# A change to a kernel

A Trainium2 kernel in raw Bass. Each change is traced through the code before it is run; then its result is given, and at the end why.

## The inputs

From the reference program:

~~~python
D_MODEL = 1024
BATCH = 1
SEQ = 512
DEPTH = 1
CHUNK = 64
MIX_WIDTH = D_MODEL
HEAD_DIM = 64
ATTN_WIDTH = MIX_WIDTH // 2
RWKV_WIDTH = MIX_WIDTH - ATTN_WIDTH
ATTN_Q_HEADS = ATTN_WIDTH // HEAD_DIM
ATTN_KV_HEADS = 2
ATTN_GROUP = ATTN_Q_HEADS // ATTN_KV_HEADS
WINDOW = 128
WINDOW_CHUNKS = WINDOW // CHUNK
ROPE_THETA = 10000.0
RWKV_HEADS = RWKV_WIDTH // HEAD_DIM
RWKV_N = HEAD_DIM
D_DECAY_LORA = 32
D_AAA_LORA = 32
D_GATE_LORA = 96
D_FF = 2816
NORM_EPS = 1e-5
RWKV_GN_EPS = 64e-5
MASK_VALUE = -1e30
Q_COLS = ATTN_Q_HEADS * HEAD_DIM
KV_COLS = ATTN_KV_HEADS * HEAD_DIM
ATTN_COLS = Q_COLS + 2 * KV_COLS
RWKV_R_END = RWKV_WIDTH
RWKV_K_END = 2 * RWKV_WIDTH
RWKV_V_END = 3 * RWKV_WIDTH
RWKV_W_END = RWKV_V_END + D_DECAY_LORA
RWKV_A_END = RWKV_W_END + D_AAA_LORA
RWKV_COLS = RWKV_A_END + D_GATE_LORA
IN_COLS = ATTN_COLS + RWKV_COLS
kernel_name = "hymba_swa_sink_rwkv7_macaron"
~~~

The reference program's inputs, by name, type and shape:

~~~text
x: float32 [1, 512, 1024]
ffn1_norm: float32 [1024]
ffn1_w_gate: float32 [1024, 2816]
ffn1_w_up: float32 [1024, 2816]
ffn1_w_down: float32 [2816, 1024]
mix_norm: float32 [1024]
w_in: float32 [1024, 2464]
attn_sinks: float32 [8]
rwkv_shift_mu: float32 [1696]
rwkv_w0: float32 [512]
rwkv_w2: float32 [32, 512]
rwkv_a0: float32 [512]
rwkv_a2: float32 [32, 512]
rwkv_g2: float32 [96, 512]
rwkv_k_k: float32 [512]
rwkv_k_a: float32 [512]
rwkv_r_k: float32 [8, 64]
rwkv_ln_w: float32 [512]
rwkv_ln_b: float32 [512]
w_out: float32 [1024, 1024]
ffn2_norm: float32 [1024]
ffn2_w_gate: float32 [1024, 2816]
ffn2_w_up: float32 [1024, 2816]
ffn2_w_down: float32 [2816, 1024]
final_norm: float32 [1024]
~~~

## The kernel

This version passes the check below. Parts that the changes do not touch are left out, as marked.

~~~python
from contextlib import ExitStack
import numpy as np
import concourse.bass as bass
from concourse import mybir
P = 128
D = 1024
T = 512
FF = 2816
HD = 64
NH = 8
KD = D // P
KF = FF // P
CH = 64
NC = T // CH
NP = 4
BLK = 16
NB = CH // BLK
IN_TILES = 20
UP_UNIT = KD * P
DOWN_UNIT = KF // 2 * P
NORM_EPS = 1e-5
GN_EPS = 64e-5
KAPPA = float(np.exp(-0.5))
SCALE = HD ** -0.5
NEG = -1e30
ALU = mybir.AluOpType
ACT = mybir.ActivationFunctionType
AX_X = mybir.AxisListType.X
F32 = mybir.dt.float32
F32R = mybir.dt.float32r
LORA, KT, RT, VT, AK, AV, QT = 0, 2, 6, 10, 14, 15, 16
G0, LW0, A0, KK0, D0, E0, BON0, X0 = 20, 24, 28, 32, 36, 40, 44, 48
ARENA = 52
# ... lines 34 to 38 left out
RSW = G0 + 2
# ... lines 40 to 42 left out
GATE_BANK = [4, 5, 6, 7]
CHUNKS = [2, 3, 4, 5, 6, 7, 0, 1]
SWAP_Q = [G0, G0 + 1, G0 + 3, G0]
PARAMS = {}
# ... lines 47 to 51 left out
NPARAM = _at
CONST = {}
# ... lines 54 to 58 left out
NCONST = _at
PHASES = [("up1", 2 * KF, UP_UNIT), ("down1", 2 * KD, DOWN_UNIT), ("win", IN_TILES, UP_UNIT),
          ("wout", KD, UP_UNIT), ("up2", 2 * KF, UP_UNIT), ("down2", 2 * KD, DOWN_UNIT)]
FIRST_UNIT = {}
# ... lines 63 to 66 left out
NRAW = 4
NHL = 2
RESID = {1: 0, 2: 2 * KD, 3: 3 * KD}
GAIN = ("g1", "gm", "g2")
def constants():
    c = np.zeros((P, NCONST), np.float32)
    def put(name, v):
        c[:, CONST[name][0]:CONST[name][0] + CONST[name][1]] = v
# ... lines 75 to 93 left out
def head_selection():
    return (np.arange(NH)[:, None] == np.arange(NH * HD)[None, :] // HD).astype(np.float32)
def build(nc, xT, w, params, sinks, w2, a2, g2, const, selection, blocks_dram, inv_dram, invt_dram, out):
    ctx = ExitStack()
    with ctx:
        def keep(name, shape, dt=F32):
            return ctx.enter_context(nc.sbuf_tensor(name, shape, dt))
        def sem(name):
            return ctx.enter_context(nc.semaphore(name))
# ... lines 103 to 107 left out
        def overlay(*layouts):
            made = []
            for n, layout in enumerate(layouts):
                scope = ExitStack()
                made += [(ctx if n == len(layouts) - 1 else scope).enter_context(nc.sbuf_tensor(*t)) for t in layout]
                if n < len(layouts) - 1:
                    scope.close()
            return made
# ... lines 116 to 126 left out
        ps = [ctx.enter_context(nc.psum_tensor(f"ps{i}", [P, T], F32)) for i in range(8)]
        def C(name, rows=P):
            a, n = CONST[name]
            return cst[0:rows, a:a + n]
        def par_col(name, i, lo=0, hi=P):
            return par[lo:hi, PARAMS[name][0] + i:PARAMS[name][0] + i + 1]
        def par_at(name, i):
            a, n = PARAMS[name]
            return par[:, a:a + n][:, i:i + 1] if isinstance(i, int) else par[:, bass.ds(i + a, 1)]
        def par_all(name):
            a, n = PARAMS[name]
            return par[:, a:a + n]
        def tiles(first, n=4):
            return arena[:, first:first + n, :]
        def by_chunk(first):
            return tiles(first).rearrange("q p (n c) -> q p n c", c=CH)
        AR = armain[:, 0:8, :].rearrange("q a b -> q (a b)").rearrange("q (p n c) -> q p n c", p=NP, n=NC)
        BK = armain[:, 8:16, :].rearrange("q a b -> q (a b)").rearrange("q (p n c) -> q p n c", p=NP, n=NC)
        OFF = side[:, 7:11, :].rearrange("q a b -> q (a b)").rearrange("q (m c) -> q m c", c=CH)
        QQ = side[:, 3:7, :].rearrange("q a b -> q (a b)").rearrange("q (m c) -> q m c", c=CH)
        UV = armain[:, 8:16, :].rearrange("q a b -> q (a b)").rearrange("q (n p c) -> q n p c", n=NC, p=NP)
        MM = tiles(M0, 16).rearrange("q a b -> q (a b)").rearrange("q (n e p c) -> q n e p c", n=NC, e=2, p=NP)
        BT = tiles(BT0, 8).rearrange("q a b -> q (a b)").rearrange("q (n p c) -> q n p c", n=NC, p=NP)
        def mats(first):
            return tiles(first).rearrange("q a b -> q (a b)").rearrange("q (m c) -> q m c", c=CH)
        AT = mats(LW0)
        TT = mats(TT0)
        DI, DIT = mats(DI0), mats(DIT0)
        Y = tiles(DI0)
        SC = side[:, 0:3, :].rearrange("q a b -> q (a b)").rearrange("q (h k) -> q h k", h=NH)
        PT1 = side[:, 3:5, :].rearrange("q a b -> q (a b)").rearrange("q (h k) -> q h k", h=NH)
        PT0 = side[:, 5:7, :].rearrange("q a b -> q (a b)").rearrange("q (h k) -> q h k", h=NH)
        AB = arena[:, X0, :].rearrange("q (e s t) -> q e s t", e=2, s=BLK)
        TB = arena[:, X0 + 1, :].rearrange("q (e t j) -> q e t j", e=2, t=BLK)
        TBT = arena[:, X0 + 2, :].rearrange("q (e j t) -> q e j t", e=2, j=BLK)
        PROD = arena[:, X0 + 3, :]
        RS = side[:, 7, 0:256].rearrange("q (p c) -> q p c", p=NP)
        ST = side[:, 8, :].rearrange("q (b p c) -> q b p c", b=2, p=NP)
        VA = arena[:, LORA + 1, :].rearrange("q (i c) -> q i c", c=P)
        VB = arena[:, AV, :].rearrange("q (i c) -> q i c", c=P)
        HALF = small[:, 0:32].rearrange("q (p n) -> q p n", p=NP)
        FAC = small[:, 32:64].rearrange("q (p n) -> q p n", p=NP)
        MX, NMX, DEN, ESK = (small[:, 64 + 8 * i:72 + 8 * i] for i in range(4))
        OMKA = small[:, 96:100]
        SINK = small[:, 104:112]
        KS, KR, KX = (small[:, 112 + 32 * i:144 + 32 * i] for i in range(3))
        MS, NR, NX = (small[:, 208 + 4 * i:212 + 4 * i] for i in range(3))
        GN_SQ = armain[:, 0:4, :]
        GD = arena[0:96, LORA, :]
        WD = arena[96:128, LORA, :]
        AD = arena[0:32, LORA + 1, :]
# ... lines 178 to 240 left out
        inv_out, inv_in = sem("inv_out"), sem("inv_in")
        s_done, s_kept = sem("s_done"), sem("s_kept")
        mx_ready = sem("mx_ready")
        e_ready = sem("e_ready")
        p_ready = sem("p_ready")
        pt_done = sem("pt_done")
        pt0_done = sem("pt0_done")
        pt_act, pt_dve = sem("pt_act"), sem("pt_dve")
        o_done, o_kept = sem("o_done"), sem("o_kept")
        off_ready = sem("off_ready")
# ... lines 251 to 253 left out
        g2_in = sem("g2_in")
        g_done, g_kept = sem("g_done"), sem("g_kept")
        r_done, r_kept = sem("r_done"), sem("r_kept")
        u_done, u_dve, u_act = sem("u_done"), sem("u_dve"), sem("u_act")
# ... lines 258 to 265 left out
        mix_lo_done = sem("mix_lo_done")
        def ge(eng, s, v):
            if not (isinstance(v, int) and v <= 0):
                eng.wait_ge(s, v)
        def units(name):
            return FIRST_UNIT[name], dict((n, k) for n, k, _ in PHASES)[name] // NRAW
        block = ctx.enter_context(nc.Block())
        @block.sync
        def _(sp):
            sp.dma_start(par[:, :], params).then_inc(par_ready, 16)
            def load(name, i, j):
                n = dict((a, c) for a, _, c in PHASES)[name]
                ge(sp, lo_done, FIRST_UNIT[name] + NRAW * i + j + 1 - NRAW)
                sp.dma_start(raw[:, j, 0:n], w[name][NRAW * i + j]).then_inc(raw_ready[j], 16)
            def load_all(name, first=0):
                with sp.Fori(first, units(name)[1]) as i:
                    for j in range(NRAW):
                        load(name, i, j)
# ... lines 284 to 315 left out
            def swap(n, src, dst):
                for a in range(4):
                    b = a ^ 1
                    sp.dma_start(arena[32 * a:32 * a + 32, dst, :],
                                 arena[32 * b:32 * b + 32, src, :]).then_inc(swap_in[n], 16)
# ... lines 321 to 354 left out
        def _(pool):
            own = [0]
            def link(ins):
                own[0] += 1
                ins.then_inc(rope_own, 1)
                pool.wait_ge(rope_own, own[0])
            def diff(t):
                pool.wait_ge(proj, t + 1)
                ge(pool, shifted, t - 1)
                d, p = arena[:, DIFF0 + t % 2, :], arena[:, t, :]
                link(nc.gpsimd.tensor_tensor(d[:, 1:T], p[:, 0:T - 1], p[:, 1:T], ALU.subtract))
                nc.gpsimd.tensor_scalar(d[:, 0:1], p[:, 0:1], -1.0, None, ALU.mult).then_inc(diffed, 1)
# ... lines 367 to 398 left out
            pool.wait_ge(z_kept, 12)
            pool.wait_ge(g_kept, 4)
            for c in range(4):
                ins = nc.gpsimd.tensor_scalar(arena[:, BON0 + c, :], arena[:, BON0 + c, :], par_col("ln_b", c), None, ALU.add)
# ... lines 403 to 408 left out
        def _(act):
            A = nc.scalar
            def split(name, i, j):
                n = dict((a, c) for a, _, c in PHASES)[name]
                u = FIRST_UNIT[name] + NRAW * i + j
                act.wait_ge(raw_ready[j], 16 * (FIRST_UNIT[name] // NRAW + i + 1))
                ge(act, w_used, u + 1 - NHL)
                A.activation(w_hi[:, j % NHL, 0:n], raw[:, j, 0:n], ACT.Copy).then_inc(hi_done, 1)
            def silu(fbase, f, slot):
                act.wait_ge(gate_done, fbase + f + 1)
                A.activation(sil[:, slot, :], sil[:, slot, :], ACT.Silu).then_inc(silu_done, 1)
            def hid_high(fbase, f, slot):
                act.wait_ge(hid_done, fbase + f + 1)
                A.activation(hid_hi[:, f, :], tmp[:, slot, :], ACT.Copy).then_inc(hid_hi_done, 1)
            def square(n, d, slot):
                if n == 0:
                    act.wait_ge(x_ready[d], 16)
                else:
                    act.wait_ge(resid_done, RESID[n] + d + 1)
                ge(act, acc_done, KD * n + d - 1)
                if n < 3:
                    A.activation(h_hi[:, d, :], x[:, d, :], ACT.Copy, scale=par_at(GAIN[n], d)).then_inc(h_hi_done, 1)
                first = isinstance(d, int) and d == 0
                A.activation(acc[:, :] if first else sil[:, slot, :], x[:, d, :], ACT.Square).then_inc(sq_done, 1)
            def root(n):
                act.wait_ge(ms_done, n + 1)
                A.activation(NR, MS, ACT.Sqrt).then_inc(ms_root, 1)
            def krt_copy(n, bank, dst):
                act.wait_ge(krt_done, n + 1)
                A.activation(arena[0:NH, dst, :], bank[0:NH, :], ACT.Copy).then_inc(krt_kept, 1)
            def ffn(n, up, down, fbase):
                def up_body(i):
                    first = isinstance(i, int) and i == 0
                    split(up, i, 0)
                    if first:
                        if n == 2:
                            square(2, KD - 2, 0)
                            square(2, KD - 1, 1)
                    else:
                        silu(fbase, 2 * i - 1, 1)
                    split(up, i, 1)
                    if first:
                        root(n)
                    else:
                        hid_high(fbase, 2 * i - 1, 1)
                    split(up, i, 2)
# ... lines 455 to 457 left out
                def down_body(i):
# ... lines 459 to 463 left out
                    if first:
                        hid_high(fbase, KF - 1, 1)
                    else:
                        square(n + 1, 2 * i - 1, 1)
                    split(down, i, 2)
# ... lines 469 to 506 left out
                    act.wait_ge(cum_ready, 1)
                    A.activation(tiles(E0), tiles(D0), ACT.Exp, scale=KAPPA).then_inc(exps, 1)
                    A.activation(tiles(LW0), tiles(LW0), ACT.Exp, scale=-KAPPA).then_inc(exps, 1)
                if t == 12:
                    A.activation(tiles(D0), tiles(D0), ACT.Exp, scale=-KAPPA).then_inc(exps, 1)
                    A.activation(FAC[:, :, 0:NC - 1], FAC[:, :, 0:NC - 1], ACT.Exp, scale=-KAPPA).then_inc(exps, 1)
            act.wait_ge(w_used, FIRST_UNIT["wout"])
            act.wait_ge(early_b, 1)
            act.wait_ge(early_a, 1)
            for half in range(2):
                ns = slice(NC // 2 * half, NC // 2 * (half + 1))
                A.activation(BK[:, :, ns, 0:CH], by_chunk(A0)[:, :, ns], ACT.Copy).then_inc(ops_act, 1)
                A.activation(AR[:, :, ns, 0:CH], by_chunk(KK0)[:, :, ns], ACT.Copy).then_inc(ops_act, 1)
            act.wait_ge(vt_done, 2)
            act.wait_ge(roped, 1)
            A.activation(VA[:, :, :], ps[0][:, :].rearrange("q (i c) -> q i c", c=P), ACT.Copy).then_inc(vt_kept, 1)
            A.activation(VB[0:CH, 0:3, :], ps[1][0:CH, 0:3 * P].rearrange("q (i c) -> q i c", c=P),
                         ACT.Copy).then_inc(vt_kept, 1)
            act.wait_ge(ops_dve, 4)
            act.wait_ge(rk_ready, 4)
            for m, n in enumerate(CHUNKS):
                act.wait_ge(bt_done, m + 1)
                A.activation(BT[:, n, :, :], ps[4 + m % 4][:, :].rearrange("q (p c) -> q p c", p=NP), ACT.Copy).then_inc(bt_kept, 1)
            act.wait_ge(mm_done, NC)
            for n in range(NC):
                act.wait_ge(v_done, n + 1)
                A.activation(UV[CH:P, n, :, :], ps[6 + n % 2][0:CH, :].rearrange("q (p c) -> q p c", p=NP),
                             ACT.Copy).then_inc(v_kept, 1)
            def gate_copy(c):
                act.wait_ge(g_done, c + 1)
                A.activation(arena[:, G0 + c, :], ps[GATE_BANK[c]][:, :], ACT.Copy).then_inc(g_kept, 1)
            def pt_copy(m):
                i, e = m // 2, m % 2
                act.wait_ge(pt_done, m + 1)
                A.activation(PT1[:, 4 * e:4 * e + 4, :], ps[5][:, :].rearrange("q (h c) -> q h c", h=4),
                             ACT.Copy).then_inc(pt_act, 1)
            def o_copy(m):
                i, e = m // 2, m % 2
                act.wait_ge(o_done, m + 1)
                r = CH * e
                A.activation(arena[r:r + CH, QT:QT + 4, P * i:P * i + P],
                             ps[7][r:r + CH, :].rearrange("q (p c) -> q p c", p=NP), ACT.Copy).then_inc(o_kept, 1)
            for n in range(NC):
                i, e = n // 2, n % 2
                k0 = CH if i == 0 else 0
                if n == 0:
                    act.wait_ge(tt_kept, 12)
                    gate_copy(0)
                    gate_copy(1)
                act.wait_ge(u_done, n + 1)
                A.activation(UV[0:CH, n, :, CH:P], ps[2][0:CH, 0:NP * CH].rearrange("q (p c) -> q p c", p=NP),
                             ACT.Copy).then_inc(u_act, 1)
                if n == 0:
                    gate_copy(2)
                    gate_copy(3)
                if n:
                    pt_copy(n - 1)
                    o_copy(n - 1)
                act.wait_ge(mx_ready, 2 * n + 2)
                for h in range(4 * e, 4 * e + 4):
                    A.activation(SC[:, h, k0:192], SC[:, h, k0:192], ACT.Exp, bias=NMX[:, h:h + 1],
                                 accum_out=DEN[:, h:h + 1])
                A.activation(ESK[:, 4 * e:4 * e + 4], ESK[:, 4 * e:4 * e + 4], ACT.Exp).then_inc(e_ready, 1)
                act.wait_ge(y_done, n + 1)
                A.activation(Y[:, :, CH * n:CH * n + CH], ps[4][:, 0:NP * CH].rearrange("q (p c) -> q p c", p=NP),
                             ACT.Copy).then_inc(y_kept, 1)
            pt_copy(NC - 1)
            act.wait_ge(pt0_done, NC - 2)
            split("wout", 0, 0)
            o_copy(NC - 1)
            def mix_high(k):
                src = arena[:, QT + k, :] if k < 4 else arena[:, DI0 + k - 4, :]
                A.activation(mix_hi[:, k, :], src, ACT.Copy).then_inc(mix_hi_done, 1)
            act.wait_ge(y_done, NC)
            act.wait_ge(o_kept, NC)
            for k in range(4):
                mix_high(k)
            split("wout", 0, 1)
            act.wait_ge(gn_kept, 4)
            A.activation(GN_SQ, Y, ACT.Square).then_inc(gn_sq, 1)
            act.wait_ge(ks_ready, 2)
            A.activation(KR, KS, ACT.Sqrt).then_inc(ks_root, 1)
            split("wout", 0, 2)
            krt_copy(1, ps[3], KRT1)
            split("wout", 0, 3)
            for k in range(4, KD):
                act.wait_ge(mix_ready, k - 3)
                mix_high(k)
            split("wout", 1, 0)
            for j in range(1, NRAW):
                split("wout", 1, j)
                square(2, 2 * j - 2, 0)
                square(2, 2 * j - 1, 1)
            ffn(2, "up2", "down2", KF)
            square(3, KD - 1, 1)
            root(3)
        @block.vector
        def _(dve):
            V = nc.vector
            own = [0]
            def link(ins):
                own[0] += 1
                ins.then_inc(dve_own, 1)
                dve.wait_ge(dve_own, own[0])
            def low(name, i, j):
                n = dict((a, c) for a, _, c in PHASES)[name]
                dve.wait_ge(hi_done, FIRST_UNIT[name] + NRAW * i + j + 1)
                V.tensor_tensor(w_lo[:, j % NHL, 0:n], raw[:, j, 0:n], w_hi[:, j % NHL, 0:n].bitcast(F32),
                                ALU.subtract).then_inc(lo_done, 1)
            def hidden(fbase, f, slot):
                dve.wait_ge(w_used, FIRST_UNIT["up1" if fbase == 0 else "up2"] + 2 * f + 2)
                ge(dve, hid_lo_done, fbase + f - 1)
                V.tensor_tensor(tmp[:, slot, :], ps[2 * slot + 1][:, :], rs[:, :], ALU.mult).then_inc(up_done, 1)
                dve.wait_ge(up_done, fbase + f + 1)
                dve.wait_ge(silu_done, fbase + f + 1)
                V.tensor_tensor(tmp[:, slot, :], tmp[:, slot, :], sil[:, slot, :], ALU.mult).then_inc(hid_done, 1)
            def gate(fbase, f, slot):
                dve.wait_ge(w_used, FIRST_UNIT["up1" if fbase == 0 else "up2"] + 2 * f + 1)
                ge(dve, hid_done, fbase + f - 1)
                V.tensor_tensor(sil[:, slot, :], ps[2 * slot][:, :], rs[:, :], ALU.mult).then_inc(gate_done, 1)
            def hid_low(fbase, f, slot):
                dve.wait_ge(hid_hi_done, fbase + f + 1)
                V.tensor_tensor(hid_lo[:, f, :], tmp[:, slot, :], hid_hi[:, f, :].bitcast(F32),
                                ALU.subtract).then_inc(hid_lo_done, 1)
            def residual(name, used, d, bank, scale):
                dve.wait_ge(w_used, FIRST_UNIT[name] + used)
                V.scalar_tensor_tensor(x[:, d, :], ps[bank][:, :], scale, x[:, d, :], ALU.mult, ALU.add).then_inc(resid_done, 1)
            def add_square(n, d, slot):
                dve.wait_ge(sq_done, KD * n + d + 1)
                if isinstance(d, int) and d == 0:
                    V.tensor_copy(small[:, 100:101], acc[:, 0:1]).then_inc(acc_done, 1)
                else:
                    dve.wait_ge(acc_done, KD * n + d)
                    V.tensor_tensor(acc[:, :], acc[:, :], sil[:, slot, :], ALU.add).then_inc(acc_done, 1)
            def inverse_root(y, xx, t, done):
                link(V.reciprocal(y, y))
                link(V.tensor_tensor(t, xx, y, ALU.mult))
                link(V.scalar_tensor_tensor(t, t, -0.5, y, ALU.mult, ALU.mult))
                V.scalar_tensor_tensor(y, t, 1.5, y, ALU.add, ALU.mult).then_inc(done, 1)
            def norm(n):
                dve.wait_ge(sum_done, n + 1)
                V.tensor_scalar(MS, ps[7][:, 0:T // P], 1.0 / D, NORM_EPS, ALU.mult, ALU.add).then_inc(ms_done, 1)
                dve.wait_ge(ms_done, n + 1)
                dve.wait_ge(ms_root, n + 1)
                inverse_root(NR, MS, NX, root_done)
            def factor(n, dst):
                dve.wait_ge(factor_done, n + 1)
                link(V.tensor_copy(dst, ps[7][:, :]))
            def h_low(n, d):
                dve.wait_ge(h_hi_done, KD * n + d + 1)
                V.scalar_tensor_tensor(h_lo[:, d, :], x[:, d, :], par_at(GAIN[n], d), h_hi[:, d, :].bitcast(F32),
                                       ALU.mult, ALU.subtract).then_inc(h_lo_done, 1)
            def wout_residual(u):
                for e in range(2):
                    residual("wout", u + 1, 2 * (u % NRAW) + e, 4 + 2 * (u % 2) + e, 1.0)
                if u >= NRAW:
                    for e in range(2):
                        h_low(2, 2 * (u - NRAW) + e)
                        add_square(2, 2 * (u - NRAW) + e, e)
            def ffn(n, up, down, fbase):
                def up_body(i):
                    first = isinstance(i, int) and i == 0
                    low(up, i, 0)
                    if first:
                        if n == 2:
                            wout_residual(KD - 1)
                    else:
                        hidden(fbase, 2 * i - 1, 1)
                    low(up, i, 1)
                    if first:
                        norm(n)
                    else:
                        hid_low(fbase, 2 * i - 1, 1)
                    low(up, i, 2)
                    if first:
                        factor(n, rs[:, :])
                    gate(fbase, 2 * i, 0)
                    hidden(fbase, 2 * i, 0)
                    low(up, i, 3)
                    gate(fbase, 2 * i + 1, 1)
                    hid_low(fbase, 2 * i, 0)
                def down_body(i):
                    first = isinstance(i, int) and i == 0
                    low(down, i, 0)
                    if first:
                        hidden(fbase, KF - 1, 1)
                    else:
                        residual(down, 4 * i, 2 * i - 1, 5, 0.5)
                        if n == 0:
                            h_low(1, 2 * i - 1)
                    low(down, i, 1)
                    if first:
                        hid_low(fbase, KF - 1, 1)
                    else:
                        add_square(n + 1, 2 * i - 1, 1)
                    low(down, i, 2)
# ... lines 703 to 718 left out
            def shift(t):
                dve.wait_ge(diffed, t + 1)
                p = arena[:, t, :]
                V.scalar_tensor_tensor(p, arena[:, DIFF0 + t % 2, :], par_col("mu", t), p, ALU.mult,
                                       ALU.add).then_inc(shifted, 1)
            def keep_proj(t):
                dve.wait_ge(w_used, FIRST_UNIT["win"] + t + 1)
                V.tensor_tensor(arena[:, t, :], ps[t % 4][:, :], arena[:, RSW, :], ALU.mult).then_inc(proj, 1)
            def substitute(first, last):
                for t in range(first, last):
                    prod = PROD[:, 0:2 * t * t].rearrange("q (e j s) -> q e j s", e=2, j=t)
                    link(V.tensor_tensor(prod, TB[:, :, 0:t, 0:t].rearrange("q e s j -> q e j s"),
                                         AB[:, :, 0:t, t].unsqueeze(2).to_broadcast([P, 2, t, t]), ALU.mult))
                    link(V.tensor_reduce(TB[:, :, t, 0:t], prod, AX_X, ALU.add))
# ... lines 733 to 802 left out
                    substitute(8, 12)
                if t == 19:
                    substitute(12, BLK)
                    V.tensor_copy(TBT, TB.rearrange("q e t j -> q e j t")).then_inc(inv_ready, 1)
            keep_proj(IN_TILES - 1)
            dve.wait_ge(w_used, FIRST_UNIT["wout"])
            dve.wait_ge(exps, 3)
            dve.wait_ge(shifted, 14)
            for half in range(2):
                ns = slice(NC // 2 * half, NC // 2 * (half + 1))
                V.tensor_tensor(BK[:, :, ns, CH:P], by_chunk(KT)[:, :, ns], by_chunk(E0)[:, :, ns], ALU.mult).then_inc(ops_dve, 1)
                V.tensor_tensor(AR[:, :, ns, CH:P], by_chunk(RT)[:, :, ns], by_chunk(D0)[:, :, ns], ALU.mult).then_inc(ops_dve, 1)
                for c in (2 * half, 2 * half + 1):
                    dve.wait_ge(z_done, 12 + c + 1)
                    V.tensor_tensor(arena[:, BON0 + c, :], ps[4 + c][:, :], arena[:, VT + c, :], ALU.mult).then_inc(z_kept, 1)
            dve.wait_ge(ops_act, 4)
            dve.wait_ge(ops_dve, 4)
            for m, n in enumerate(CHUNKS):
                if m == 4:
                    dve.wait_ge(at_kept, 4)
                    V.tensor_tensor(OFF, AT, C("offblock").unsqueeze(1).to_broadcast([P, 32, CH]), ALU.mult).then_inc(off_ready, 1)
                    dve.wait_ge(off_ready, 1)
                dve.wait_ge(mm_done, m + 1)
                for e in range(2):
                    V.tensor_tensor(MM[:, n, e, :, :], ps[2 * (m % 2) + e][:, :].rearrange("q (p c) -> q p c", p=NP),
                                    C("mmask").unsqueeze(1).to_broadcast([P, NP, P]), ALU.mult).then_inc(mm_kept, 1)
            for g in range(4):
                dve.wait_ge(q_done, g + 1)
                V.tensor_copy(QQ[:, 8 * g:8 * g + 8, :], ps[g][:, :].rearrange("q (m c) -> q m c", c=CH)).then_inc(q_kept, 1)
            for k in range(4, 4 * NB):
                g = k % 4
                dve.wait_ge(tt_done, k - 3)
                V.tensor_tensor(TT[:, 8 * g:8 * g + 8, :], ps[k % 6][:, :].rearrange("q (m c) -> q m c", c=CH),
                                DIT[:, 8 * g:8 * g + 8, :], ALU.add).then_inc(tt_kept, 1)
            def normalize(m):
                hs = slice(NP * (m % 2), NP * (m % 2) + NP)
                k0 = CH if m < 2 else 0
                dve.wait_ge(e_ready, m + 1)
                link(V.tensor_tensor(DEN[:, hs], DEN[:, hs], ESK[:, hs], ALU.add))
                link(V.reciprocal(DEN[:, hs], DEN[:, hs]))
                V.tensor_tensor(SC[:, hs, k0:192], SC[:, hs, k0:192],
                                DEN[:, hs].unsqueeze(2).to_broadcast([P, NP, 192 - k0]), ALU.mult).then_inc(p_ready, 1)
            def pt0_copy(m):
                if m >= 2:
                    dve.wait_ge(pt0_done, m - 1)
                    V.tensor_copy(PT0[0:CH, NP * (m % 2):NP * (m % 2) + NP, :],
                                  ps[6][0:CH, :].rearrange("q (h c) -> q h c", h=NP)).then_inc(pt_dve, 1)
            for n in range(NC):
                e = n % 2
                if n:
                    normalize(n - 1)
                dve.wait_ge(r_done, n + 1)
                V.tensor_copy(RS, ps[0][:, 0:NP * CH].rearrange("q (p c) -> q p c", p=NP)).then_inc(r_kept, 1)
                dve.wait_ge(u_done, n + 1)
                V.tensor_copy(UV[0:CH, n, :, 0:CH], ps[1][0:CH, 0:NP * CH].rearrange("q (p c) -> q p c", p=NP)).then_inc(u_dve, 1)
                if n:
                    pt0_copy(n - 1)
                if n < NC - 1:
                    dve.wait_ge(st_done, n + 1)
                    delta = ps[3][:, 0:NP * CH].rearrange("q (p c) -> q p c", p=NP)
                    new = ST[:, (n + 1) % 2]
                    if n:
                        link(V.tensor_tensor(new, delta, ST[:, n % 2], ALU.add))
                        delta = new
                    else:
                        dve.wait_ge(exps, 4)
                    V.tensor_tensor(new, delta, FAC[:, :, n:n + 1].to_broadcast([P, NP, CH]), ALU.mult).then_inc(st_kept, 1)
                hs = slice(NP * e, NP * e + NP)
                k0 = CH if n < 2 else 0
                for b in range(2):
                    dve.wait_ge(s_done, 2 * n + b + 1)
                    V.scalar_tensor_tensor(SC[:, NP * e + 2 * b:NP * e + 2 * b + 2, k0:192],
                                           ps[5 + b][:, 0:384].rearrange("q (h k) -> q h k", h=2)[:, :, k0:192], SCALE,
                                           C("winmask")[:, k0:192].unsqueeze(1).to_broadcast([P, 2, 192 - k0]),
                                           ALU.mult, ALU.add).then_inc(s_kept, 1)
                dve.wait_ge(s_kept, 2 * n + 2)
                link(V.tensor_reduce(MX[:, hs], SC[:, hs, k0:192], AX_X, ALU.max))
                link(V.tensor_tensor(MX[:, hs], MX[:, hs], SINK[:, hs], ALU.max))
                V.tensor_scalar(NMX[:, hs], MX[:, hs], -1.0, None, ALU.mult).then_inc(mx_ready, 1)
                V.tensor_tensor(ESK[:, hs], SINK[:, hs], MX[:, hs], ALU.subtract).then_inc(mx_ready, 1)
            normalize(NC - 1)
            pt0_copy(NC - 1)
            def mix_low(k):
                dve.wait_ge(mix_hi_done, k + 1)
                src = arena[:, QT + k, :] if k < 4 else arena[:, DI0 + k - 4, :]
                V.tensor_tensor(mix_lo[:, k, :], src, mix_hi[:, k, :].bitcast(F32), ALU.subtract).then_inc(mix_lo_done, 1)
            dve.wait_ge(o_done, NC)
            low("wout", 0, 0)
            for c in range(4):
                dve.wait_ge(gn_done, c + 1)
                V.scalar_tensor_tensor(arena[:, DI0 + c, :], ps[c][:, :], -1.0 / HD, arena[:, DI0 + c, :],
                                       ALU.mult, ALU.add).then_inc(gn_kept, 1)
            for k in range(4):
                mix_low(k)
            dve.wait_ge(ks_done, 2)
            V.tensor_scalar(KS, ps[0][:, 0:32], 1.0 / HD, GN_EPS, ALU.mult, ALU.add).then_inc(ks_ready, 1)
            low("wout", 0, 1)
            dve.wait_ge(ks_ready, 2)
            dve.wait_ge(ks_root, 2)
            inverse_root(KR, KS, KX, kr_ready)
            low("wout", 0, 2)
            wout_residual(0)
            low("wout", 0, 3)
            wout_residual(1)
            for c in range(4):
                y = arena[:, DI0 + c, :]
                dve.wait_ge(gn_done, 4 + c + 1)
                link(V.tensor_tensor(y, y, ps[c][:, :], ALU.mult))
                dve.wait_ge(tail_ready, 4)
                link(V.tensor_tensor(y, y, arena[:, G0 + c, :], ALU.mult))
                V.tensor_tensor(y, y, arena[:, BON0 + c, :], ALU.add).then_inc(mix_ready, 1)
            for k in range(4, KD):
                mix_low(k)
            low("wout", 1, 0)
            wout_residual(2)
            wout_residual(3)
            for j in range(1, NRAW):
                low("wout", 1, j)
                wout_residual(NRAW + j - 1)
            ffn(2, "up2", "down2", KF)
            residual("down2", 2 * KD, KD - 1, 5, 0.5)
            add_square(3, KD - 1, 1)
            norm(3)
            dve.wait_ge(factor_done, 4)
            for k in range(KD):
                V.scalar_tensor_tensor(x[:, k, :], x[:, k, :], par_col("gf", k), ps[7][:, :], ALU.mult, ALU.mult).then_inc(y_ready, 1)
        @block.tensor
        def _(pe):
            M = nc.tensor
            def product(bank, j, cols, hi, lo, start, stop):
                whi, wlo = w_hi[:, j % NHL, cols:cols + P], w_lo[:, j % NHL, cols:cols + P]
                M.matmul(ps[bank][:, :], whi, hi, start=start, stop=False)
                M.matmul(ps[bank][:, :], whi, lo, start=False, stop=False)
                return M.matmul(ps[bank][:, :], wlo, hi, start=False, stop=stop)
            def unit(name, i, j, bank, hi, lo, k0, nk, last_k, h_base=None):
                pe.wait_ge(lo_done, FIRST_UNIT[name] + NRAW * i + j + 1)
                for k in range(nk):
                    if h_base is not None:
                        pe.wait_ge(h_lo_done, h_base + k + 1)
                    ins = product(bank, j, k * P, hi[:, k0 + k, :], lo[:, k0 + k, :], k0 + k == 0, k0 + k == last_k)
                ins.then_inc(w_used, 1)
            def norm_sum(n):
                pe.wait_ge(acc_done, KD * (n + 1))
                if n == 0:
                    pe.wait_ge(const_ready, 32)
                for i in range(T // P):
                    ins = M.matmul(ps[7][:, i:i + 1], acc[:, P * i:P * i + P], C("ones")[:, 0:1], start=True, stop=True)
                ins.then_inc(sum_done, 1)
            def norm_factor(n):
                pe.wait_ge(root_done, n + 1)
                for i in range(T // P):
                    ins = M.matmul(ps[7][:, P * i:P * i + P], NR[:, i:i + 1].to_broadcast([P, P]), C("ident"),
                                   start=True, stop=True)
                ins.then_inc(factor_done, 1)
            def ffn(n, up, down, fbase):
                def up_body(i):
                    for j in range(NRAW):
                        if j % 2 == 0:
                            ge(pe, up_done, fbase + 2 * i + j // 2 - 1)
                        first = isinstance(i, int) and i == 0 and j == 0
                        unit(up, i, j, j, h_hi, h_lo, 0, KD, KD - 1, KD * n if first else None)
                        if first:
                            norm_sum(n)
                        if isinstance(i, int) and j == 1:
                            norm_factor(n)
                def down_body(i):
                    for j in range(NRAW):
                        if isinstance(i, int) and j < 2:
                            pe.wait_ge(hid_lo_done, fbase + KF // 2 * (j + 1))
                        if j % 2 == 0:
                            ge(pe, resid_done, RESID[n + 1] + 2 * i + j // 2 - 1)
                        unit(down, i, j, 4 + j // 2, hid_hi, hid_lo, KF // 2 * (j % 2), KF // 2, KF - 1)
                up_body(0)
# ... lines 976 to 981 left out
            def win_unit(i, j):
                ge(pe, proj, NRAW * i + j - 3)
                first = isinstance(i, int) and i == 0 and j == 0
                unit("win", i, j, j, h_hi, h_lo, 0, KD, KD - 1, KD if first else None)
                if first:
                    norm_sum(1)
                if isinstance(i, int) and (i, j) == (0, 1):
                    norm_factor(1)
            def win_body(i):
                for j in range(NRAW):
                    win_unit(i, j)
            def head_sums(src, bank):
                for i in range(T // P):
                    for p in range(NP):
                        c = NH * i + 2 * p
                        ins = M.matmul(ps[bank][:, c:c + 2], src[:, p, P * i:P * i + P], C("headones")[:, 0:P:CH],
                                       start=True, stop=True)
                ins.then_inc(ks_done, 1)
            def heads_first(bank):
                for i in range(T // P):
                    ins = M.transpose(ps[bank][0:NH, P * i:P * i + P], KR[:, NH * i:NH * i + NH], C("ident"))
                ins.then_inc(krt_done, 1)
            def spread_heads(bank, select, values, done):
                for p in range(NP):
                    M.matmul(ps[bank + p][:, :], arena[0:NH, select, P * p:P * p + P], arena[0:NH, values, :],
                             start=True, stop=True).then_inc(done, 1)
# ... lines 1008 to 1031 left out
            def triangles(g):
                for n in (2 * g, 2 * g + 1):
                    for p in range(NP):
                        for e in range(2):
                            r, m = CH * e, (n % 2 * NP + p) * CH
                            ins = M.matmul(ps[4 + g][r:r + CH, m:m + CH], arena[r:r + CH, A0 + p, CH * n:CH * n + CH],
                                           arena[r:r + CH, KK0 + p, CH * n:CH * n + CH], start=True, stop=True)
                ins.then_inc(at_done, 1)
# ... lines 1040 to 1061 left out
            for m, n in enumerate(CHUNKS):
                if m in (0, 2):
                    pe.wait_ge(ops_act, 2 if m == 0 else 4)
                    pe.wait_ge(ops_dve, 2 if m == 0 else 4)
                ge(pe, mm_kept, 2 * (m - 1))
                for p in range(NP):
                    for e in range(2):
                        r = CH * e
                        ins = M.matmul(ps[2 * (m % 2) + e][:, p * P:p * P + P], BK[r:r + CH, p, n, :],
                                       AR[r:r + CH, p, n, :], start=True, stop=True)
                ins.then_inc(mm_done, 1)
                if m < 4:
                    pe.wait_ge(z_kept, 9 + m)
                ge(pe, bt_kept, m - 3)
                for p in range(NP):
                    ins = M.transpose(ps[4 + m % 4][:, p * P:p * P + P], BK[:, p, n, :], C("ident"))
                ins.then_inc(bt_done, 1)
            pe.wait_ge(off_ready, 1)
            pe.wait_ge(inv_in, 16 * 4 * NB)
            def by_matrix(bank, g, lhs, rhs, done):
                for m in range(8 * g, 8 * g + 8):
                    for e in range(2):
                        r = CH * e
                        ins = M.matmul(ps[bank][r:r + CH, m % 8 * CH:m % 8 * CH + CH], lhs[r:r + CH, m, :], rhs[r:r + CH, m, :],
                                       start=True, stop=True)
                ins.then_inc(done, 1)
            for k in range(4 * NB):
                g = k % 4
                if k < 4:
                    pe.wait_ge(mm_kept, 2 * NC - 2 + k // 2 * 2)
                if k == 1:
                    pe.wait_ge(bt_kept, NC)
                if 6 <= k < 10:
                    pe.wait_ge(q_kept, k - 5)
                if k >= 10:
                    pe.wait_ge(tt_kept, k - 9)
                if k < 4:
                    by_matrix(k, g, OFF, DI, q_done)
                else:
                    pe.wait_ge(q_kept, g + 1)
                    if k >= 8:
                        pe.wait_ge(tt_kept, k - 7)
                    by_matrix(k % 6, g, QQ, DIT if k < 8 else TT, tt_done)
                if k % 2:
                    n = k // 2
                    ge(pe, v_kept, n - 1)
                    for p in range(NP):
                        ins = M.transpose(ps[6 + n % 2][0:CH, p * P:p * P + P], arena[:, VT + p, CH * n:CH * n + CH], C("ident"))
                    ins.then_inc(v_done, 1)
            def scores(m):
                i, r = m // 2, CH * (m % 2)
                k0 = CH if i == 0 else 0
                ge(pe, pt_act, m)
                ge(pe, pt_dve, m - 2)
                for b in range(2):
                    for p in (2 * b, 2 * b + 1):
                        c = p % 2 * 192
                        ins = M.matmul(ps[5 + b][:, c + k0:c + 192], arena[r:r + CH, QT + p, P * i:P * i + P],
                                       arena[r:r + CH, AK, P * i - CH + k0:P * i + P], start=True, stop=True)
                    ins.then_inc(s_done, 1)
            def transpose_own(m):
                pe.wait_ge(p_ready, m + 1)
                for p in range(NP):
                    ins = M.transpose(ps[5][:, p * P:p * P + P], SC[:, NP * (m % 2) + p, CH:192], C("ident"))
                ins.then_inc(pt_done, 1)
            def transpose_before(m):
                if m >= 2:
                    for p in range(NP):
                        ins = M.transpose(ps[6][0:CH, p * P:p * P + P], SC[:, NP * (m % 2) + p, 0:CH], C("ident"))
                    ins.then_inc(pt0_done, 1)
            def attend(m):
                i, e = m // 2, m % 2
                pe.wait_ge(pt_act, m + 1)
                ge(pe, pt_dve, m - 1)
                ge(pe, o_kept, m)
                for p in range(NP):
                    o = ps[7][CH * e:CH * e + CH, p * P:p * P + P]
                    ins = M.matmul(o, VA[:, i, CH * e:CH * e + CH], PT1[:, NP * e + p, :], start=True, stop=i == 0)
                    if i:
                        ins = M.matmul(o, VB[0:CH, i - 1, CH * e:CH * e + CH], PT0[0:CH, NP * e + p, :],
                                       start=False, stop=True)
                ins.then_inc(o_done, 1)
            def quadrants():
                return [(p, e, CH * e) for p in range(NP) for e in range(2)]
            def gate(c):
                M.matmul(ps[GATE_BANK[c]][:, :], g2_t[:, c * P:c * P + P], GD, start=True, stop=True).then_inc(g_done, 1)
            pe.wait_ge(g2_in, 16)
            pe.wait_ge(tt_kept, 8)
            gate(0)
            gate(1)
            pe.wait_ge(v_kept, NC)
            pe.wait_ge(zeroed, 3)
            pe.wait_ge(roped, 5)
            pe.wait_ge(tt_kept, 12)
            for n in range(NC):
                ge(pe, r_kept, n)
                for p, e, r in quadrants():
                    ins = M.matmul(ps[0][r:r + CH, p * CH:p * CH + CH], MM[:, n, e, p, 0:CH], UV[:, n, p, r:r + CH],
                                   start=p == 0, stop=n == 0 and p == NP - 1)
                if n:
                    pe.wait_ge(st_kept, n)
                    for p, e, r in quadrants():
                        ins = M.matmul(ps[0][r:r + CH, p * CH:p * CH + CH], AR[r:r + CH, p, n, 0:CH], ST[r:r + CH, n % 2, p, :],
                                       start=False, stop=p == NP - 1)
                ins.then_inc(r_done, 1)
                if n:
                    transpose_own(n - 1)
                else:
                    gate(2)
                pe.wait_ge(r_kept, n + 1)
                for p, e, r in quadrants():
                    ins = M.matmul(ps[1 + e][0:CH, p * CH:p * CH + CH], TT[r:r + CH, n * NP + p, :], RS[r:r + CH, p, :],
                                   start=True, stop=True)
                ins.then_inc(u_done, 1)
                if n:
                    transpose_before(n - 1)
                else:
                    gate(3)
                pe.wait_ge(u_dve, n + 1)
                pe.wait_ge(u_act, n + 1)
                if n < NC - 1:
                    for p, e, r in quadrants():
                        ins = M.matmul(ps[3][r:r + CH, p * CH:p * CH + CH], BT[:, n, p, r:r + CH], UV[:, n, p, r:r + CH],
                                       start=True, stop=True)
                    ins.then_inc(st_done, 1)
                if n == 0:
                    pe.wait_ge(g_kept, 4)
                scores(n)
                if n:
                    attend(n - 1)
                ge(pe, y_kept, n)
                for p, e, r in quadrants():
                    o = ps[4][r:r + CH, p * CH:p * CH + CH]
                    ins = M.matmul(o, UV[:, n, p, r:r + CH], MM[:, n, e, p, CH:P], start=True, stop=n == 0)
                    if n:
                        ins = M.matmul(o, ST[r:r + CH, n % 2, p, :], AR[r:r + CH, p, n, CH:P], start=False, stop=True)
                ins.then_inc(y_done, 1)
            transpose_own(NC - 1)
            transpose_before(NC - 1)
            attend(NC - 1)
            def wout_unit(u):
                half = u // NRAW
                pe.wait_ge(lo_done, FIRST_UNIT["wout"] + u + 1)
                if u >= 2:
                    pe.wait_ge(resid_done, KD + 2 * (u - 1))
                for e in range(2):
                    for k in range(4):
                        ins = product(4 + 2 * (u % 2) + e, u, (4 * e + k) * P, mix_hi[:, 4 * half + k, :],
                                      mix_lo[:, 4 * half + k, :], k == 0, k == 3)
                ins.then_inc(w_used, 1)
            pe.wait_ge(y_kept, NC)
            for c in range(4):
                M.matmul(ps[c][:, :], C("headones"), arena[:, DI0 + c, :], start=True, stop=True).then_inc(gn_done, 1)
            pe.wait_ge(gn_sq, 1)
            head_sums(GN_SQ, 0)
            pe.wait_ge(mix_lo_done, 4)
            wout_unit(0)
            pe.wait_ge(kr_ready, 2)
            heads_first(3)
            wout_unit(1)
            pe.wait_ge(krt_kept, 2)
            pe.wait_ge(select_in, 32)
            spread_heads(0, SELECT1, KRT1, gn_done)
            for u in range(2, NRAW):
                wout_unit(u)
            pe.wait_ge(mix_lo_done, KD)
            for u in range(NRAW, 2 * NRAW):
                wout_unit(u)
            ffn(2, "up2", "down2", KF)
            norm_sum(3)
            norm_factor(3)
def unit_layout(wt, nk):
    k, n = wt.shape
    return np.ascontiguousarray(
        wt.reshape(k // (nk * P), nk, P, n // P, P).transpose(3, 0, 2, 1, 4).reshape(-1, P, nk * P))
def columns(v):
    return v.reshape(-1, P).T
def kernel(**inputs):
    import concourse.bacc as _bacc
    from concourse.bass_utils import run_bass_kernel_spmd as _run
    g = {k: np.asarray(v) for k, v in inputs.items()}
    nq, nkv = NH * HD, 2 * HD
    r0 = nq + 2 * nkv
    w_in, w_out = g["w_in"], g["w_out"]
    heads = np.arange(NH).reshape(2, NP).T.ravel()
    q_cols = (heads[:, None] * HD + np.arange(HD)[None, :]).ravel()
    lo = r0 + 3 * nq
    rw = np.concatenate([np.arange(lo + 64, lo + 160), np.arange(lo, lo + 32), np.arange(lo + 32, lo + 64),
                         np.arange(lo + 64, lo + 160), np.arange(r0 + nq, r0 + 2 * nq), np.arange(r0, r0 + nq),
# ... lines 1251 to 1253 left out
    def up_units(a, b):
        return np.ascontiguousarray(np.stack([unit_layout(a, KD), unit_layout(b, KD)], 1).reshape(2 * KF, P, UP_UNIT))
# ... lines 1256 to 1269 left out
    d = {n: nc.dram_tensor(n, a.shape, F32, kind="ExternalInput").ap() for n, a in arrays.items()}
    out = nc.dram_tensor("out", (P, KD, T), F32, kind="ExternalOutput").ap()
    scratch = [nc.dram_tensor(n, (P, 2, BLK, BLK), F32, kind="Internal").ap() for n in ("blocks", "inverses", "inverses_t")]
# ... lines 1273 to 1277 left out
~~~

## The check

Each version is built for the chip and then run in the instruction-level simulator with its race detector on. The run must end, and the outputs must be finite and agree with the reference within bounds. A version can fail by a data race, a semaphore race, a deadlock, NaN or inf, wrong values, a read of memory that it has not written, or a refusal by the build. The simulator fills memory that was never written with NaN and refuses most reads of bytes that still belong to an earlier tile. The race detector takes semaphore waits and drains, with what follows from them, as order. Queue order serves between TensorE's matmuls and transposes, except in the row-tile case below; on another engine it does not order a compute instruction's write after an earlier compute instruction's read, whatever the distance. It also counts as data races, when nothing orders them, two engines on one PSUM bank and 32-partition quadrant, reads included; two matmuls from different row tiles of one tiling mode into one bank and quadrant; and two Pool instructions in which different Q7 cores both read or both write the same 16 partitions, the cores being counted from each operand's start partition. A wait on an engine's compute instruction covers its earlier compute instructions. Most reads of SBUF or PSUM bytes last written under another tensor's name are refused, padding included.

## Change 1, to the kernel above

~~~diff
--- before.py
+++ after.py
@@ -553,15 +553,14 @@
                     act.wait_ge(tt_kept, 12)
                     gate_copy(0)
                     gate_copy(1)
+                if n < 2:
+                    gate_copy(2 + n)
                 act.wait_ge(u_done, n + 1)
                 A.activation(UV[0:CH, n, :, CH:P], ps[2][0:CH, 0:NP * CH].rearrange("q (p c) -> q p c", p=NP),
                              ACT.Copy).then_inc(u_act, 1)
-                if n == 0:
-                    gate_copy(2)
-                    gate_copy(3)
-                if n:
-                    pt_copy(n - 1)
-                    o_copy(n - 1)
+                if n >= 2:
+                    pt_copy(n - 2)
+                    o_copy(n - 2)
                 act.wait_ge(mx_ready, 2 * n + 2)
                 for h in range(4 * e, 4 * e + 4):
                     A.activation(SC[:, h, k0:192], SC[:, h, k0:192], ACT.Exp, bias=NMX[:, h:h + 1],
@@ -570,6 +569,8 @@
                 act.wait_ge(y_done, n + 1)
                 A.activation(Y[:, :, CH * n:CH * n + CH], ps[4][:, 0:NP * CH].rearrange("q (p c) -> q p c", p=NP),
                              ACT.Copy).then_inc(y_kept, 1)
+            pt_copy(NC - 2)
+            o_copy(NC - 2)
             pt_copy(NC - 1)
             act.wait_ge(pt0_done, NC - 2)
             split("wout", 0, 0)
@@ -849,14 +850,14 @@
                                   ps[6][0:CH, :].rearrange("q (h c) -> q h c", h=NP)).then_inc(pt_dve, 1)
             for n in range(NC):
                 e = n % 2
-                if n:
-                    normalize(n - 1)
                 dve.wait_ge(r_done, n + 1)
                 V.tensor_copy(RS, ps[0][:, 0:NP * CH].rearrange("q (p c) -> q p c", p=NP)).then_inc(r_kept, 1)
                 dve.wait_ge(u_done, n + 1)
                 V.tensor_copy(UV[0:CH, n, :, 0:CH], ps[1][0:CH, 0:NP * CH].rearrange("q (p c) -> q p c", p=NP)).then_inc(u_dve, 1)
                 if n:
-                    pt0_copy(n - 1)
+                    normalize(n - 1)
+                if n >= 2:
+                    pt0_copy(n - 2)
                 if n < NC - 1:
                     dve.wait_ge(st_done, n + 1)
                     delta = ps[3][:, 0:NP * CH].rearrange("q (p c) -> q p c", p=NP)
@@ -881,6 +882,7 @@
                 V.tensor_scalar(NMX[:, hs], MX[:, hs], -1.0, None, ALU.mult).then_inc(mx_ready, 1)
                 V.tensor_tensor(ESK[:, hs], SINK[:, hs], MX[:, hs], ALU.subtract).then_inc(mx_ready, 1)
             normalize(NC - 1)
+            pt0_copy(NC - 2)
             pt0_copy(NC - 1)
             def mix_low(k):
                 dve.wait_ge(mix_hi_done, k + 1)
@@ -1111,8 +1113,9 @@
             def scores(m):
                 i, r = m // 2, CH * (m % 2)
                 k0 = CH if i == 0 else 0
-                ge(pe, pt_act, m)
-                ge(pe, pt_dve, m - 2)
+                ge(pe, pt_act, m - 1)
+                ge(pe, pt_dve, m - 3)
+                ge(pe, s_kept, 2 * m)
                 for b in range(2):
                     for p in (2 * b, 2 * b + 1):
                         c = p % 2 * 192
@@ -1121,6 +1124,7 @@
                     ins.then_inc(s_done, 1)
             def transpose_own(m):
                 pe.wait_ge(p_ready, m + 1)
+                pe.wait_ge(s_kept, 2 * min(m + 2, NC))
                 for p in range(NP):
                     ins = M.transpose(ps[5][:, p * P:p * P + P], SC[:, NP * (m % 2) + p, CH:192], C("ident"))
                 ins.then_inc(pt_done, 1)
@@ -1164,19 +1168,17 @@
                         ins = M.matmul(ps[0][r:r + CH, p * CH:p * CH + CH], AR[r:r + CH, p, n, 0:CH], ST[r:r + CH, n % 2, p, :],
                                        start=False, stop=p == NP - 1)
                 ins.then_inc(r_done, 1)
-                if n:
-                    transpose_own(n - 1)
+                if n >= 2:
+                    transpose_own(n - 2)
                 else:
-                    gate(2)
+                    gate(2 + n)
                 pe.wait_ge(r_kept, n + 1)
                 for p, e, r in quadrants():
                     ins = M.matmul(ps[1 + e][0:CH, p * CH:p * CH + CH], TT[r:r + CH, n * NP + p, :], RS[r:r + CH, p, :],
                                    start=True, stop=True)
                 ins.then_inc(u_done, 1)
-                if n:
-                    transpose_before(n - 1)
-                else:
-                    gate(3)
+                if n >= 2:
+                    transpose_before(n - 2)
                 pe.wait_ge(u_dve, n + 1)
                 pe.wait_ge(u_act, n + 1)
                 if n < NC - 1:
@@ -1184,11 +1186,11 @@
                         ins = M.matmul(ps[3][r:r + CH, p * CH:p * CH + CH], BT[:, n, p, r:r + CH], UV[:, n, p, r:r + CH],
                                        start=True, stop=True)
                     ins.then_inc(st_done, 1)
-                if n == 0:
-                    pe.wait_ge(g_kept, 4)
+                if n < 2:
+                    pe.wait_ge(g_kept, 3 + n)
                 scores(n)
-                if n:
-                    attend(n - 1)
+                if n >= 2:
+                    attend(n - 2)
                 ge(pe, y_kept, n)
                 for p, e, r in quadrants():
                     o = ps[4][r:r + CH, p * CH:p * CH + CH]
@@ -1196,9 +1198,13 @@
                     if n:
                         ins = M.matmul(o, ST[r:r + CH, n % 2, p, :], AR[r:r + CH, p, n, CH:P], start=False, stop=True)
                 ins.then_inc(y_done, 1)
-            transpose_own(NC - 1)
-            transpose_before(NC - 1)
-            attend(NC - 1)
+            for m in (NC - 2, NC - 1):
+                if m == NC - 1:
+                    pe.wait_ge(pt_act, m)
+                    pe.wait_ge(pt_dve, m - 2)
+                transpose_own(m)
+                transpose_before(m)
+                attend(m)
             def wout_unit(u):
                 half = u // NRAW
                 pe.wait_ge(lo_done, FIRST_UNIT["wout"] + u + 1)
~~~

### Trace

1. The hunks, in order.
 - ACT loop: `gate_copy(2 + n)` for n<2, ahead of the `u_done` wait. `pt_copy` and `o_copy` now lag by two (banks 5 and 7, PT1, QT).
 - ACT tail: adds `pt_copy(NC - 2)` and `o_copy(NC - 2)`.
 - DVE loop: `normalize(n - 1)` moves behind the `u_dve` copy; `pt0_copy` lags by two (bank 6, PT0).
 - DVE tail: adds `pt0_copy(NC - 2)`.
 - `scores`: waits become `pt_act` m-1, `pt_dve` m-3, `s_kept` 2m.
 - `transpose_own`: adds `s_kept` 2*min(m+2, NC).
 - PE loop: transposes and `attend` use n-2; gate 3 moves to n=1; the `g_kept` wait becomes 3+n for n<2.
 - PE tail: runs m=6 and m=7, with `pt_act` 7 and `pt_dve` 5 before m=7.

2. Gates. GATE_BANK puts gates 2 and 3 in banks 6 and 7. Both banks held the v transposes, and `pe.wait_ge(v_kept, NC)` precedes the loop.
 At n=0 PE issues gate(2), giving g_done 3. ACT copies gates 0, 1 and 2, giving g_kept 3. Then `scores(0)` takes banks 5 and 6 and y takes bank 4, all freed by that count.
 Gate(3) runs at n=1 into bank 7, whose first later writer is `attend(0)` at n=2; g_kept 4 is waited for at n=1. ACT at n=1 waits g_done 4 before its u copy, and PE issues gate(3) before u, so there is no cycle.
 The pool's `g_kept` 4 wait still covers all four copies. The left-out SP lines might reuse the gate operands GD or g2_t; the printed lines cannot settle that.

3. Bank 5: can the transposes overwrite unread scores? In iteration n, m=n-2, the wait is s_kept 2n, which counts both copies of `scores(0)` to `scores(n-1)`. At n=2 that is 4, given by DVE in n=1; at n=5 it is 10; at the tail m=6 it is min(8, 8)*2 = 16, and m=7 is also 16. The score reads are finished.
 In the other direction, `scores(n)` needs `pt_copy(n-2)`, the (n-1)th increment of pt_act, and waits for m-1 = n-1. Exact.

4. Bank 6. `transpose_before(n-2)` follows `transpose_own(n-2)` in the PE queue, hence follows its s_kept wait. `pt0_copy(n-2)` is pt_dve increment n-3, since copies begin at m=2. `scores(n)` waits for n-3, so the count agrees: at n=4 it is 1, at n=7 it is 4.
 At n=2 and 3 no transpose entered bank 6; s_kept 2m protects the preceding scores there. Consecutive scores alternate row groups 0-63 and 64-127, but that same wait places a DVE completion between them, so no two row tiles meet.

5. Bank 7. `attend(m)` waits `o_kept` m. In iteration n, m=n-2; `o_copy(0)` to `o_copy(n-3)` give n-2 increments, complete in ACT iteration n-1. `o_copy(n-2)` waits o_done n-1, raised by this iteration's attend. It writes the QT rows and columns that `scores(n-2)` read, earlier in the PE queue than that increment.
 `scores(n)` reads the same row half but another column block, so nothing is overwritten early.

6. SC has two halves, chosen by m%2. With lag two, `transpose_own(n-2)` reads the half that DVE refills in iteration n. DVE's refill waits s_done 2n+1 and 2n+2, raised by `scores(n)`, which follows both transposes in PE order; a wait on an engine's compute instruction covers its earlier compute instructions.
 The same-engine write after `normalize(n-2)` is ordered too: that op raises p_ready n-1, `transpose_own(n-2)` waits for it, then s_done returns to DVE. `normalize(n-1)` touches the other half. This was the riskiest buffer, and it holds.

7. Statistics. MX and NMX of half e are rewritten in DVE iteration n. The old NMX reader is ACT's Exp of n-2, and the last old MX reader is DVE's ESK subtraction. `normalize(n-2)` in iteration n-1 waited e_ready n-1, and ACT raised that after mx_ready 2n-2, so both readers are behind.
 ACT writes DEN at n after mx_ready 2n+2, which covers `normalize(n-2)`. ESK's DVE read there is followed by a `link` wait. The Trainium skill's Vector engine page warns that the pipeline drain alone does not make a dependent read safe; each of these chains has a semaphore.

8. PT1 and PT0 halves. `pt_copy(n-2)` reuses the half read by `attend(n-4)` in PE iteration n-2; pt_done n-1 is raised later in the PE queue. `pt0_copy(n-2)` waits pt0_done n-3, raised by `transpose_before(n-2)`, also later. `attend(n-2)` waits pt_act n-1 and pt_dve n-3, precisely its own copies. At m=2 pt_dve must reach 1, written at n=4 by `pt0_copy(2)`. For i=0 PT0 is not read.

9. Does a cycle form in a middle trip, n=4?
 - PE: st_kept 4 and p_ready 3 and s_kept 8 come from DVE n=3. It raises r_done 5 and pt_done 3, awaits r_kept 5, then raises u_done 5 and pt0_done 1.
 - DVE: RS copy, u copy, then `normalize(3)` on e_ready 4 from ACT n=3, then `pt0_copy(2)` gives pt_dve 1.
 - ACT: u_act 5, `pt_copy(2)` gives pt_act 3, then waits o_done 3.
 - PE: u_dve and u_act pass, st_done 5, `scores(4)` with pt_act 3, pt_dve 1, s_kept 8, then `attend(2)` with o_kept 2 gives o_done 3. y follows.
 ACT n=3 reaches e_ready 4 after `o_copy(1)`, which needs o_done 2 from PE n=3, before PE's n=4 waits. No cycle.

10. First trips. At n=1 PE runs no transpose; `scores(1)` waits s_kept 2 and g_kept 4. ACT n=1 copies gate 3, u, then awaits mx_ready 4. DVE's `normalize(0)` needs e_ready 1 from ACT n=0. Nothing blocks.

11. Tail. PE m=6: p_ready 7 from DVE n=7, s_kept 16, pt_done 7, pt0_done 5; `attend(6)` waits pt_act 7, pt_dve 5, o_kept 6. ACT supplies `pt_copy(6)`; DVE reaches `pt0_copy(6)` after `normalize(7)`, whose e_ready 8 ACT raised in n=7. o_done 7 frees `o_copy(6)`.
 Then m=7: pt_act 7 and pt_dve 5 clear banks 5 and 6, p_ready 8 passes, pt_done 8 and pt0_done 6 rise. ACT's `pt0_done` NC-2 = 6 is reached, so `split("wout", 0, 0)` still follows every SC transpose. `attend(7)` waits pt_act 8, pt_dve 6, o_kept 7, all issued.

12. Recurrence. RS is rewritten after r_done n+1, behind u(n-1) in PE order. Bank 3 reuse waits st_kept; banks 1 and 2 wait u_dve and u_act. ST's old slot was read by y(n-1), before r_done n+1. The normalize move alters none of these. New operands are existing legal forms, and each new s_kept wait has DVE alone as incrementer.

13. The counts match the two-step lag everywhere printed. The riskiest access is the transpose into bank 5, closed by `pe.wait_ge(s_kept, 2 * min(m + 2, NC))`. The remaining doubt is the unprinted reuse of the gate operands. The forecast is a pass.

Verdict before the run: it passes the check (chance of passing: 86 in 100).

### Result

The version passed the check.

## Why change 1 passed

A near version failed with a data race:

~~~text
PsumBankConflict: PSUM bank conflict (core 0): PE WRITE(ps5) and the earlier DVE READ(ps5) both use PSUM bank 5, partitions 0-31, and nothing orders them: the earlier instruction is DVE instruction #378 and engine PE is only synchronized with DVE instructions through #377.
[cut]
~~~

From that version to this one:

~~~diff
--- before.py
+++ after.py
@@ -1125,4 +1125,5 @@
             def transpose_own(m):
                 pe.wait_ge(p_ready, m + 1)
+                pe.wait_ge(s_kept, 2 * min(m + 2, NC))
                 for p in range(NP):
                     ins = M.transpose(ps[5][:, p * P:p * P + P], SC[:, NP * (m % 2) + p, CH:192], C("ident"))
~~~

The easiest place to break was PSUM bank 5. With the two-step lag, `transpose_own(m)` writes `ps[5]` in PE trip m+2, just after `scores(m + 1)` filled that bank.

`p_ready` m+1 cannot protect it. DVE now raises it from `normalize(m)` after the `u_dve` copy of trip m+1, before that trip's score copies out of `ps[5 + b]`. PE's `st_kept` wait reaches later, to the `FAC` multiply, but the next DVE instruction is the b = 0 copy from `ps[5]`.

The near version lacks only `pe.wait_ge(s_kept, 2 * min(m + 2, NC))`. Its message names a DVE read of ps5, #378, with PE synchronized only through #377. Likely #377 is the `FAC` multiply and #378 the first score copy; the message prints no source line.

The wait demands both copies of every score through m+1: 4 for m = 0, capped at 16 for m = 6 and 7. In the earlier kernel `normalize(n - 1)` followed those copies in DVE order, so `p_ready` covered them.

The deciding rule, that two engines on one bank and quadrant need an order even against a read, is in the message and the Trainium skill's PSUM page. A chip run of the near version: not run.

The trace in hindsight. Step 3 decided it: at m = n-2 the wait is `s_kept` 2n, so 4 at n = 2, 10 at n = 5 and 16 for both tail transposes, which covers both copies of `scores(0)` to `scores(n-1)`. Step 13 named that same line as the closer of the riskiest access, and the near run confirms it. The trace did not spell out why `p_ready` and `st_kept` fall short. Steps 2 and 13 left open whether unprinted lines reuse the gate operands; the pass settles that for the simulator only.

To carry over. To carry over, as a rule: when a lag is added between a PSUM bank's reader and its next writer on another engine, find the last read before the overwrite and check that some wait counts that read itself or a later compute instruction of the reader's engine, or that an explicit drain of that engine, with what follows from it, orders the two, since an older semaphore raised earlier on the reader's queue no longer covers it.
